# A change to a kernel

A Trainium2 kernel in raw Bass. Each change is traced through the code before it is run; then its result is given, and at the end why.

## The inputs

From the reference program:

~~~python
D_MODEL = 1024
BATCH = 1
SEQ = 1024
DEPTH = 2
DEC_BATCH = 8
DEC_SEQ = 1
PAST_LEN = 256
PAGE_SIZE = 128
N_A_LAYERS = DEPTH // 2
N_B_LAYERS = DEPTH - N_A_LAYERS
EXPAND = 2
D_INNER = EXPAND * D_MODEL
HEADDIM_A = 64
N_HEADS_A = D_INNER // HEADDIM_A
D_STATE = 128
N_GROUPS_A = 8
HEADS_PER_GROUP = N_HEADS_A // N_GROUPS_A
CONV_W = 4
CONV_DIM = D_INNER + 2 * N_GROUPS_A * D_STATE
IN_PROJ_A = D_INNER + CONV_DIM + N_HEADS_A
SSD_CHUNK = 128
DT_MIN = 0.001
DT_MAX = 0.1
HEAD_DIM_B = 64
N_HEADS_B = D_MODEL // (2 * HEAD_DIM_B)
QK_WIDTH_B = N_HEADS_B * 2 * HEAD_DIM_B
V_WIDTH_B = N_HEADS_B * 2 * HEAD_DIM_B
Q_BLOCK = 128
ROPE_THETA = 10000.0
D_FF = 4 * D_MODEL
DN_ALPHA = (2 * DEPTH) ** 0.25
DN_BETA = (8 * DEPTH) ** -0.25
LN_EPS = 1e-5
RMS_EPS = 1e-5
kernel_name = 'yoco_mamba2_diffattn_step'
~~~

The reference program's inputs, by name, type and shape:

~~~text
x_prompt: float32 [1, 1024, 1024]
x_sample: float32 [8, 1, 1024]
state_conv: float32 [1, 8, 3, 4096]
state_ssm: float32 [1, 8, 32, 64, 128]
cache_k: float32 [20, 128, 8, 2, 64]
cache_v: float32 [20, 128, 8, 128]
page_table: int32 [8, 2]
w_in_a: float32 [1, 1024, 6176]
conv_w_a: float32 [1, 4, 4096]
conv_b_a: float32 [1, 4096]
dt_bias_a: float32 [1, 32]
a_log_a: float32 [1, 32]
d_skip_a: float32 [1, 32]
norm_a: float32 [1, 2048]
w_out_a: float32 [1, 2048, 1024]
w_kv: float32 [1024, 2048]
w_q_b: float32 [1, 1024, 1024]
lambda_q1_b: float32 [1, 64]
lambda_k1_b: float32 [1, 64]
lambda_q2_b: float32 [1, 64]
lambda_k2_b: float32 [1, 64]
subln_b: float32 [1, 128]
w_o_b: float32 [1, 1024, 1024]
w_up: float32 [2, 1024, 4096]
w_down: float32 [2, 4096, 1024]
ln_g: float32 [2, 2, 1024]
ln_b: float32 [2, 2, 1024]
~~~

## The kernel

This version passes the check below. Parts that the changes do not touch are left out, as marked.

~~~python
import math
from contextlib import ExitStack
import numpy as np
import concourse.bass as bass
from concourse import mybir
F32 = mybir.dt.float32
F32R = mybir.dt.float32r
BF16 = mybir.dt.bfloat16
I32 = mybir.dt.int32
ALU = mybir.AluOpType
ACT = mybir.ActivationFunctionType
AX = mybir.AxisListType
P = 128
D = 1024
SEQ = 1024
NB = 8
T = SEQ + NB
NCH = 3
CW = T // NCH
KD = D // P
D_INNER = 2048
GN = 1024
HEADS_A = 32
GROUPS = 8
R = HEADS_A // GROUPS
CHUNK = 128
CHUNKS = SEQ // CHUNK
CONV_DIM = D_INNER + 2 * GN
# ... lines 29 to 31 left out
D_FF = 4096
PAST = 256
PAGES = PAST // P
PHYS = NB * PAGES * 5 // 4
ALPHA = 4.0 ** 0.25
# ... lines 37 to 39 left out
FFB = D_FF // 512
MIX_HEAD_JOBS, MIX_HEAD_UNITS = 6, 6
MIX_JOBS, MIX_UNITS = 4 + 8 + 2, 4 + 2 + 2
ATT_JOBS, ATT_UNITS = 3 + 8, 3 + 1
MLP_JOBS, MLP_UNITS = FFB * 12, FFB * 8
J_MIX, U_MIX = 1, 1
J_MLP0, U_MLP0 = J_MIX + GROUPS * MIX_JOBS, U_MIX + GROUPS * MIX_UNITS
J_ATT, U_ATT = J_MLP0 + MLP_JOBS, U_MLP0 + MLP_UNITS
J_MLP1, U_MLP1 = J_ATT + HEADS_B * ATT_JOBS, U_ATT + HEADS_B * ATT_UNITS
# ... lines 49 to 57 stand in the diff
        self.j, self.u = job0, unit0
        self.i, self.dj, self.du = i, jobs, units
    def job(self, n=1):
        j = self.i * self.dj + self.j
        self.j += n
        return j + 1, 3 * j
    def unit(self):
        u = self.u
        self.u += 1
        return u % 2, self.i * self.du + u + 1
def program(nc, a, o):
    with ExitStack() as ctx:
        def sb(name, shape, dt=F32, into=None):
            return (into or ctx).enter_context(nc.sbuf_tensor(name, shape, dt))
        def sem(name):
            return ctx.enter_context(nc.semaphore(name))
        xh = sb("xh", [P, KD, T], F32R)
        xl = sb("xl", [P, KD, T], F32R)
        acc = sb("acc", [P, KD, T])
# ... lines 77 to 81 left out
        wh, wl = [wh0, wh1], [wl0, wl1]
        ident = sb("ident", [P, P])
        ones = sb("ones", [P, 3, P])
# ... lines 85 to 90 stand in the diff
        xbc = sb("xbc", [P, 4, T], F32, m)
        zs = sb("zs", [P, 2, T], F32, m)
# ... lines 93 to 106 left out
        scv = sb("scv", [P, 4, 3, NB], F32, m)
        pall = sb("pall", [P, GROUPS, 24], F32, m)
        pg = sb("pg", [P, 24], F32, m)
        cnew = sb("cnew", [P, 4, 11], F32, m)
# ... lines 111 to 117 stand in the diff
        m.close()
        m = ctx.enter_context(ExitStack())
        dtx = sb("dtx", [HEADS_A, T + NB], F32, m)
        dtt = sb("dtt", [HEADS_A, T], F32, m)
        scanm = sb("scanm", [HEADS_A, T], F32, m)
# ... lines 123 to 128 stand in the diff
        ah = sb("ah", [P, 1, T], F32R, m)
        al = sb("al", [P, 1, T], F32R, m)
        ob = sb("ob", [P, T], F32, m)
# ... lines 132 to 139 left out
        pp = sb("pp", [P, 2048], F32, m)
# ... lines 141 to 149 left out
        subg = sb("subg", [P, 1], F32, m)
# ... lines 151 to 156 left out
        ssc = sb("ssc", [P, PAGES, 2, NB], F32, m)
        wsm = sb("wsm", [P, 3, NB], F32, m)
        m.close()
        m = ctx.enter_context(ExitStack())
# ... lines 161 to 170 stand in the diff
        csd = nc.dram_tensor("csd", [2, HEADS_A, T + NB], F32, kind="Internal").ap()
        kgat = nc.dram_tensor("kgat", [NB * PAGES, P, D], F32, kind="Internal").ap()
        vgat = nc.dram_tensor("vgat", [NB * PAGES, P, D], F32, kind="Internal").ap()
        raw_in = [sem("raw_in0"), sem("raw_in1")]
        w_split = sem("w_split")
        unit_begun = sem("unit_begun")
        chunk_full = sem("chunk_full")
        bank_free = [sem(f"bank_free{c}") for c in range(NCH)]
        names = """const_in attc_in x_in x_hi x_ready outs ptab_in gathered
            dt_raw dt_abs dt_exp dt_soft a_neg cs_hi cs_lo cs_stored tok_ps tok_cp end_ps cd_done dte_arg dte_exp tok_done
# ... lines 181 to 193 stand in the diff
        def _(sp):
            for u in range(2):
                sp.dma_start(wraw[:, u], a["wstream"][u]).then_inc(raw_in[u], 16)
            sp.dma_start(acc[:], a["xT"]).then_inc(s["x_in"], 16)
            for dst, name in ((ident, "ident"), (ones, "ones"), (lnp, "lnp"), (row127, "row127"),
                              (capm, "capm"), (pall, "par"), (a32, "a32"), (scanm, "scanm")):
                sp.dma_start(dst[:], a[name]).then_inc(s["const_in"], 16)
# ... lines 201 to 207 left out
            sp.wait_ge(s["outs"], 16 * N_OUTS)
        @block.gpsimd
        def _(pool):
            def split(slot, loaded, begun):
                pool.wait_ge(raw_in[slot], loaded)
                if begun is not None:
                    pool.wait_ge(unit_begun, begun)
                nc.gpsimd.tensor_tensor(wh[slot][:].rearrange("p k m -> p (k m)"), wraw[:, slot].rearrange("p k m -> p (k m)"),
                                        one[:].to_broadcast([P, 8 * P]), ALU.mult)
                pool.drain()
                nc.gpsimd.tensor_tensor(wl[slot][:], wraw[:, slot], wh[slot][:].bitcast(F32),
                                        ALU.subtract).then_inc(w_split, 1)
# ... lines 220 to 228 left out
        def _(pe):
# ... lines 230 to 241 left out
            def unit(at):
                slot, nth = at.unit()
                pe.wait_ge(w_split, nth)
                return slot
            def jobs(at, n, kt, rh, rlo):
                for j in range(n):
                    if (j * kt) % 8 == 0:
                        slot = unit(at)
                    credits, done = at.job()
                    for c in range(NCH):
                        chunk_of((slot, credits, done), c, j % (8 // kt), kt, rh, rlo)
            pe.wait_ge(s["x_ready"], KD)
# ... lines 254 to 258 left out
            for k, src in enumerate((cs, dtx)):
                for c in range(CHUNKS):
                    last = nc.tensor.transpose(aux[:, 0, (k * CHUNKS + c) * HEADS_A:(k * CHUNKS + c + 1) * HEADS_A],
                                               src[:, c * CHUNK:(c + 1) * CHUNK], ident[0:HEADS_A, 0:HEADS_A])
            last.then_inc(s["tok_ps"], 1)
# ... lines 264 to 279 stand in the diff
                    slot = unit(at)
                outs = []
                def out_jobs(first):
                    for j in (first, first + 1):
# ... lines 284 to 286 left out
                        credits, done = at.job()
# ... lines 288 to 293 left out
                for c in range(CHUNKS):
                    cols = slice(c * CHUNK, (c + 1) * CHUNK)
# ... lines 296 to 323 left out
                    mm(aux[:, 3, 256:512], bt[:], xe[:], start=True, stop=True).then_inc(s["ssd_b"], 1)
                    if c == S_STEP:
                        for t in range(2):
                            last = mm(aux[:, 4, t * 16:t * 16 + 16], selt[:, t], csg[:, SEQ:SEQ + 16], start=True, stop=True)
                        last.then_inc(s["bcs_full"], 1)
                    if S_STEP < c <= S_STEP + 4:
# ... lines 330 to 334 left out
                        for b in range(4):
                            col = SEQ + 4 * (k // 2) + b
                            last = mm(aux[:, 4, b * 128:(b + 1) * 128], xbc[:, 2 + k % 2, col:col + 1].to_broadcast([P, P]),
                                      ident[:], start=True, stop=True)
                        last.then_inc(s["bc_full"], 1)
            at = Place(J_MIX, U_MIX)
            project_group(at, 0, False)
            scan_group(at, 0, False)
            with pe.Fori(1, GROUPS) as n:
# ... lines 344 to 371 stand in the diff
                    down(at, 0, (hb + 2 * i) * 12 + 12)
                    up(at)
                    down(at, 1, (hb + 2 * i) * 12 + 24)
                at = Place(j0 + 4 + 24 * (FFB // 2 - 1), u0 + 4 + 16 * (FFB // 2 - 1))
# ... lines 376 to 381 left out
            def perm_of(nth):
                pe.wait_ge(s["raw_full"], nth)
                for c in range(NCH):
                    last = mm(aux[:, 2 + c, 0:CW], perm[:], raw[:, c * CW:(c + 1) * CW], start=True, stop=True)
                last.then_inc(s["perm_full"], 1)
            def project_head(at, n, new, fin):
# ... lines 388 to 396 left out
                if fin:
# ... lines 398 to 402 left out
                    last.then_inc(s["srow_full"], 1)
# ... lines 404 to 413 left out
                if fin:
                    pe.wait_ge(s["wsm_ready"], p + 1)
                    pe.wait_ge(s["pv_in"], 16 * p + 16)
                    for b in range(NB):
                        for g in range(PAGES):
                            last = mm(aux[:, 1, 32 + b:33 + b], past[:, b * PAGES + g], wsm[:, g, b:b + 1],
                                      start=(g == 0), stop=(g == PAGES - 1))
                    last.then_inc(s["so_full"], 1)
                if new:
# ... lines 423 to 431 stand in the diff
                        last = nc.tensor.transpose(aux[:, 3 + c // 4, (c % 4) * 128:(c % 4) * 128 + 128],
                                                   raw[:, c * 128:(c + 1) * 128], ident[:])
                    last.then_inc(s["vt_ps"], 1)
                if fin:
                    pe.wait_ge(s["a_lo"], p + 1)
                    jobs(at, 8, 1, ah, al)
            def attend(n):
                def scores(i):
                    rows = slice(i * 128, (i + 1) * 128)
                    width = (i + 1) * 128
                    for m_ in range(2):
# ... lines 443 to 455 left out
                        last.then_inc(s["s_full"], 1)
                def turn(i):
                    pe.wait_ge(s["w_ready"], 8 * n + i + 1)
                    for k in range(i + 1):
                        last = nc.tensor.transpose(jb[:, k // 4, (k % 4) * 128:(k % 4) * 128 + 128],
                                                   pp[:, k * 128:(k + 1) * 128], ident[:])
                    last.then_inc(s["wt_ps"], 1)
                def values(i):
                    pe.wait_ge(s["wt_ready"], 8 * n + i + 1)
                    for k in range(i + 1):
                        for p, (vv, ww) in enumerate(((vth, wth), (vtl, wth), (vth, wtl))):
                            last = mm(jb[:, 2, 0:128], vv[:, k], ww[:, k], start=(k == 0 and p == 0),
                                      stop=(k == i and p == 2))
                    last.then_inc(s["pv_full"], 1)
                pe.wait_ge(s["vt_ready"], n + 1)
                scores(0)
                for i in range(8):
                    if i < 7:
                        scores(i + 1)
                    if i:
                        values(i - 1)
# ... lines 477 to 483 stand in the diff
            attend(0)
            with pe.Fori(1, HEADS_B) as n:
                at = Place(J_ATT + 3 - ATT_JOBS, U_ATT + 3 - ATT_UNITS, n, ATT_JOBS, ATT_UNITS)
# ... lines 487 to 493 left out
        def _(act):
            af = nc.scalar.activation
            for b in range(NCH):
                act.sem_inc(bank_free[b], 1)
# ... lines 498 to 501 left out
            act.dma_start(o["conv_old"], a["conv_keep"]).then_inc(s["outs"], 16)
# ... lines 503 to 516 left out
            af(dtt[:], dtt[:], ACT.Ln, bias=1.0).then_inc(s["dt_exp"], 1)
            act.wait_ge(s["dt_soft"], 1)
            af(csh[:], cs[:], ACT.Copy).then_inc(s["cs_hi"], 1)
            act.wait_ge(s["tok_ps"], 1)
            af(tok[:, 0:2], aux[:, 0].rearrange("p (k c h) -> p k c h", k=2, c=CHUNKS), ACT.Copy).then_inc(s["tok_cp"], 1)
# ... lines 522 to 530 left out
            def take(c, done, dst, func, **kw):
                act.wait_ge(chunk_full, done + c + 1)
                af(dst, jb[:, c, 0:CW], func, **kw).then_inc(bank_free[c], 1)
            def norm_sums(p):
                for t in range(2):
                    act.wait_ge(s["yg_ready"], 2 * p + t + 1)
# ... lines 537 to 543 stand in the diff
                    af(yh[:, t], y[:, t], ACT.Copy).then_inc(s["y_hi"], 1)
            def project_group(at, n, fin):
                if fin:
                    norm_sums(n - 1)
                    act.wait_ge(s["ssd_b"], 8 * n)
                    act.wait_ge(s["s_out"], 32 * n)
# ... lines 550 to 552 left out
                for t in range(4):
                    _, done = at.job()
# ... lines 555 to 559 left out
                    if t == 0 and fin:
                        act.wait_ge(s["cnew_out"], 16 * n)
                    af(cnew[:, t], pre[:, t % 2, 4 + SEQ - 3:4 + T], ACT.Copy).then_inc(s["pre_full"], 1)
                    if t == 0 and fin:
# ... lines 564 to 570 stand in the diff
            def scan_group(at, n, out):
                if out:
                    at.job(8)
# ... lines 574 to 577 left out
                for c in range(CHUNKS):
# ... lines 579 to 581 left out
                    af(bt[:], aux[:, 2, 256:384], ACT.Copy).then_inc(s["bt_ready"], 1)
                    act.wait_ge(s["d_ready"], x + 1)
                    af(dm[:, 0], dm[:, 0], ACT.Exp).then_inc(s["e_ready"], 1)
                    for t, zc in Z_FILL.get(c, ()):
                        if zc == 0:
                            _, done = at.job()
# ... lines 588 to 597 left out
                    if c == S_STEP:
# ... lines 599 to 601 left out
                        af(dts[:], v[:, :, 8:16], ACT.Copy).then_inc(s["dec_ready"], 1)
                    if c == 7:
                        act.wait_ge(s["s_new"], n + 1)
                        for t in range(2):
                            act.dma_start(o["ssm_s"][:, bass.ds(2 * n + t, 1)].rearrange("p a b n -> p (a b) n"),
                                          pre[:, t, 4:4 + SEQ].rearrange("p (b n) -> p b n", b=NB)).then_inc(s["s_out"], 16)
                act.wait_ge(s["h_done"], 8 * n + 8)
                act.dma_start(o["ssm_p"][:, bass.ds(n, 1)].rearrange("p a q -> p (a q)"), hst[:]).then_inc(s["h_out"], 16)
# ... lines 610 to 612 left out
            with act.Fori(1, GROUPS) as n:
                at = Place(J_MIX + 6 - MIX_JOBS, 0, n, MIX_JOBS, 0)
                project_group(at, n, True)
                scan_group(at, n, True)
            norm_sums(GROUPS - 1)
# ... lines 618 to 654 stand in the diff
                    at.job(8)
                    act.wait_ge(s["relu_done"], hb + 2 * i + 1)
                    up(at, 0, hb + 2 * i + 2)
                    at.job(8)
                    act.wait_ge(s["relu_done"], hb + 2 * i + 2)
                up(Place(j0 + 4 + 24 * (FFB // 2 - 1), 0), 1, hb + FFB - 1)
            act.wait_ge(s["h_out"], 16 * GROUPS)
            act.wait_ge(s["s_out"], 32 * GROUPS)
            act.wait_ge(s["cnew_out"], 16 * GROUPS)
# ... lines 664 to 670 stand in the diff
            act.dma_start(lamv[:], a["lamv"].partition_broadcast(P)).then_inc(s["attc_in"], 16)
            act.wait_ge(s["gathered"], 16 * 2 * NB * PAGES)
            act.wait_ge(s["lam_sum"], 1)
            af(lam[:, 0:2], lam[:, 0:2], ACT.Exp).then_inc(s["lam_exp"], 1)
            def project_head(at, n, new, fin):
                p = n - 1
                if new:
                    _, done = at.job()
# ... lines 679 to 684 left out
                if new:
                    act.wait_ge(s["rope_done"], 2 * n + 1)
                    af(qh[:], rot[:], ACT.Copy).then_inc(s["qk_hi"], 1)
# ... lines 688 to 691 left out
                if new:
                    _, done = at.job()
# ... lines 694 to 697 left out
                    af(kh[:], rot[:], ACT.Copy).then_inc(s["qk_hi"], 1)
                    act.dma_start(o["kT"][:, bass.ds(n, 1)].rearrange("p a t -> p (a t)"), rot[:]).then_inc(s["k_out"], 16)
                if fin:
                    act.wait_ge(s["o_smp"], p + 1)
                    af(pp[:, 0:T], ob[:], ACT.Square).then_inc(s["osq_done"], 1)
                if new:
                    _, done = at.job()
# ... lines 705 to 711 stand in the diff
                    act.drain().then_inc(s["raw_v"], 1)
                    act.wait_ge(s["raw_v"], n + 1)
                    act.dma_start(o["vT"][:, bass.ds(n, 1)].rearrange("p a t -> p (a t)"), raw[:]).then_inc(s["v_out"], 16)
                    act.wait_ge(s["vt_ps"], n + 1)
                    af(vth[:], aux[:, 3:5].rearrange("p a (b c) -> p (a b) c", b=4), ACT.Copy).then_inc(s["vt_hi"], 1)
                if fin:
                    act.wait_ge(s["on_ready"], p + 1)
                    af(ah[:, 0], ob[:], ACT.Copy).then_inc(s["a_hi"], 1)
                    at.job(8)
            def attend(n):
                act.dma_start(past[:], kgat[:, :, bass.ds(n * P, P)].rearrange("g t d -> t g d")).then_inc(s["pk_in"], 16)
                def output(i):
                    act.wait_ge(s["pv_full"], 8 * n + i + 1)
                    af(ob[:, i * 128:(i + 1) * 128], jb[:, 2, 0:128], ACT.Copy).then_inc(s["o_ready"], 1)
# ... lines 726 to 760 left out
        def _(dve):
            tt, ts, stt = nc.vector.tensor_tensor, nc.vector.tensor_scalar, nc.vector.scalar_tensor_tensor
            drain = dve.drain
            def f(ap):
                return ap.bitcast(F32)
# ... lines 766 to 787 left out
            tt(csl[:], cs[:], f(csh[:]), ALU.subtract).then_inc(s["cs_lo"], 1)
# ... lines 789 to 794 left out
            def add_job(at, k):
                _, done = at.job()
                for c in range(NCH):
                    cols = slice(c * CW, (c + 1) * CW)
                    dve.wait_ge(chunk_full, done + c + 1)
                    tt(acc[:, k, cols], jb[:, c, 0:CW], acc[:, k, cols], ALU.add).then_inc(bank_free[c], 1)
            def accumulate(at):
# ... lines 802 to 807 stand in the diff
                w = lambda k: pg[:, 4 * t + k:4 * t + k + 1]
                ts(ct[:], src[:, 4:4 + T], w(3), pg[:, 16 + t:17 + t], ALU.mult, ALU.add)
# ... lines 810 to 818 left out
            def gate(p):
                for t in range(2):
                    tt(y[:, t], y[:, t], zs[:, t], ALU.mult)
                    drain().then_inc(s["yg_ready"], 1)
# ... lines 823 to 834 stand in the diff
                    dve.wait_ge(s["y_hi"], 2 * p + t + 1)
                    tt(yl[:, t], y[:, t], f(yh[:, t]), ALU.subtract).then_inc(s["y_lo"], 1)
            def project_group(n, fin):
                if fin:
                    gate(n - 1)
                nc.vector.tensor_copy(pg[:], pall[:, bass.ds(n, 1)].rearrange("p a k -> p (a k)"))
                drain()
                dve.wait_ge(s["scv_in"], 16 * n + 16)
# ... lines 843 to 851 stand in the diff
            two = lambda ap: ap.rearrange("p (t l) -> p t l", t=2)
            b4 = lambda ap: ap.unsqueeze(2).to_broadcast([P, 4, P])
# ... lines 854 to 926 left out
            with dve.Fori(1, GROUPS) as n:
                at = Place(J_MIX + 6 + 4 - MIX_JOBS, 0, n, MIX_JOBS, 0)
# ... lines 929 to 984 stand in the diff
                    down(at)
                    up(at, 0, hb + 2 * i + 2)
                    down(at)
# ... lines 988 to 994 stand in the diff
            dve.wait_ge(s["attc_in"], 16 * N_ATTC)
            tt(lamv[:, 0:2], lamv[:, 0:2], lamv[:, 2:4], ALU.mult)
            drain()
            nc.vector.tensor_reduce(lam[:, 0:2], lamv[:, 0:2], AX.X, ALU.add)
# ... lines 999 to 1007 left out
            cv = lambda ap: ap.rearrange("p (c w) -> p c w", c=NCH)
# ... lines 1009 to 1022 left out
            def project_head(at, n, new, fin):
# ... lines 1024 to 1063 left out
                if fin:
                    dve.wait_ge(s["o_ready"], 8 * p + 8)
                    if new:
                        rope(n, 1)
# ... lines 1068 to 1082 stand in the diff
                    tt(vtl[:], aux[:, 3:5].rearrange("p a (b c) -> p (a b) c", b=4), f(vth[:]), ALU.subtract)
                    drain().then_inc(s["vt_ready"], 1)
                if fin:
# ... lines 1086 to 1092 stand in the diff
                    tt(wtl[:, 0:i + 1], jb[:, 0:2].rearrange("p a (b c) -> p (a b) c", b=4)[:, 0:i + 1],
                       f(wth[:, 0:i + 1]), ALU.subtract)
                    drain().then_inc(s["wt_ready"], 1)
                for i in range(8):
                    width = (i + 1) * 128
                    for m_ in range(2):
                        e = 16 * n + 2 * i + m_
                        dve.wait_ge(s["s_full"], e + 1)
                        src = aux[:, 2 * m_:2 * m_ + 2].rearrange("p a b -> p (a b)")[:, 0:width]
                        nc.vector.tensor_reduce(st[:, 6 + m_:7 + m_], src, AX.X, ALU.max)
                        drain()
                        ts(st[:, m_:m_ + 1], st[:, 6 + m_:7 + m_], -SCALE, None, ALU.mult).then_inc(s["nmax_ready"], 1)
# ... lines 1105 to 1132 left out
    at = [0]
# ... lines 1134 to 1152 left out
        up = _tiles(w_up[layer])
# ... lines 1154 to 1176 left out
        order = [[2 * g, 2 * g + 1, 16 + g, 24 + g] for g in range(GROUPS)]
# ... lines 1178 to 1188 left out
    a32 = np.zeros((HEADS_A, 4), np.float32)
# ... lines 1190 to 1192 left out
    lnp = np.stack([f("ln_g").reshape(4, D), f("ln_b").reshape(4, D)], 1)
# ... lines 1194 to 1201 left out
    ones = np.zeros((P, 3, P), np.float32)
# ... lines 1203 to 1218 left out
    inv = (np.float32(10000.0) ** (-np.arange(half, dtype=np.float32) / half)).astype(np.float32)
# ... lines 1220 to 1257 left out
    new = np.zeros((CONV_DIM // P, P, 11), np.float32)
# ... lines 1259 to 1261 left out
    new = new.reshape(CONV_DIM, 11)
# ... lines 1263 to 1271 left out
~~~

## The check

Each version is built for the chip and then run in the instruction-level simulator with its race detector on. The run must end, and the outputs must be finite and agree with the reference within bounds. A version can fail by a data race, a semaphore race, a deadlock, NaN or inf, wrong values, a read of memory that it has not written, or a refusal by the build. The simulator fills memory that was never written with NaN and refuses most reads of bytes that still belong to an earlier tile. The race detector takes semaphore waits and drains, with what follows from them, as order. Queue order serves between TensorE's matmuls and transposes, except in the row-tile case below; on another engine it does not order a compute instruction's write after an earlier compute instruction's read, whatever the distance. It also counts as data races, when nothing orders them, two engines on one PSUM bank and 32-partition quadrant, reads included; two matmuls from different row tiles of one tiling mode into one bank and quadrant; and two Pool instructions in which different Q7 cores both read or both write the same 16 partitions, the cores being counted from each operand's start partition. A wait on an engine's compute instruction covers its earlier compute instructions. Most reads of SBUF or PSUM bytes last written under another tensor's name are refused, padding included.

## Change 1, to the kernel above

~~~diff
--- before.py
+++ after.py
@@ -49,9 +49,11 @@
 UNITS = U_MLP1 + MLP_UNITS
 Z_FILL = {3: ((0, 0),), 4: ((0, 1), (0, 2)), 5: ((1, 0),), 6: ((1, 1),), 7: ((1, 2),)}
 S_STEP = 2
+UP_ORDER = [(j, c) for j in range(4) for c in range(NCH)]
+UP_ORDER_AFTER_NORM = [(j, c) for c in range(NCH) for j in range(2)] + UP_ORDER[6:]
 N_CONST = 9
 N_ATTC = 8
-N_OUTS = 1 + KD
+N_OUTS = 1 + NCH
 class Place:
     def __init__(self, job0, unit0, i=0, jobs=0, units=0):
         assert units % 2 == 0
@@ -85,6 +87,7 @@
         lnp = sb("lnp", [P, 4, 2, KD])
         eps = sb("eps", [P, 1])
         one = sb("one", [P, 1])
+        rstd = sb("rstd", [P, 2, 9])
         m = ctx.enter_context(ExitStack())
         yh = sb("yh", [P, 2, T], F32R, m)
         yl = sb("yl", [P, 2, T], F32R, m)
@@ -111,7 +114,6 @@
         dec = sb("dec", [P, 2, 8], F32, m)
         dts = sb("dts", [P, 2, 8], F32, m)
         xdt = sb("xdt", [P, 2, 8], F32, m)
-        a32 = sb("a32", [HEADS_A, 4], F32, m)
         ct = sb("ct", [P, T], F32, m)
         st2 = sb("st2", [P, 512], F32, m)
         gn = sb("gn", [P, 2], F32, m)
@@ -123,6 +125,7 @@
         cs = sb("cs", [HEADS_A, T + NB], F32, m)
         csh = sb("csh", [HEADS_A, T + NB], F32R, m)
         csl = sb("csl", [HEADS_A, T + NB], F32R, m)
+        a32 = sb("a32", [HEADS_A, 4], F32, m)
         row127 = sb("row127", [P, P], F32, m)
         m.close()
         m = ctx.enter_context(ExitStack())
@@ -161,10 +164,10 @@
         hh = [sb(f"hh{b}", [P, 4, T], F32R, m) for b in range(2)]
         hl = [sb(f"hl{b}", [P, 4, T], F32R, m) for b in range(2)]
         rl = sb("rl", [P, 4, CW], F32, m)
+        ln0 = sb("ln0", [P, T], F32, m)
         m.close()
         m = ctx.enter_context(ExitStack())
-        ln0 = sb("ln0", [P, T], F32, m)
-        lnq = sb("lnq", [P, 2, T], F32, m)
+        lnq = sb("lnq", [P, 2, KD, CW], F32, m)
         m.close()
         jb = ctx.enter_context(nc.psum_tensor("jb", [P, NCH, 512], F32))
         aux = ctx.enter_context(nc.psum_tensor("aux", [P, 5, 512], F32))
@@ -181,13 +184,13 @@
             sel_done par_half csg_in scv_in cnew_full cnew_out pre_full conv_done tanh_done xbc_done z_full z_done bc_full bc_used a_hi a_lo
             h_zero ssd_in ssd_off ssd_b bt_ready e2_ready d_ready e_ready m_ready h_done h_out
             s_in bcs_full dec_ready bb_full cb_full s_new s_out
-            yg_ready sq_done sq_sum rms_full rms_sqrt yn_ready y_hi y_lo
+            yg_ready sq_done sq_sum rms_full rms_sqrt rms_inv rms_scale yn_ready y_hi y_lo
             relu_done h_sq h_ready
-            ln_sum ln_mu ln_cent ln_sq ln_add ln_var ln_std ln_norm ln_aff ln_hi ln_lo
+            ln_sum ln_mu ln_cent ln_sq ln_add ln_var ln_std ln_inv ln_scale ln_norm ln_hi ln_lo
             lam_sum lam_exp lam_done raw_full perm_full rope_done qk_hi qk_lo k_out raw_v vt_ps vt_hi vt_ready v_out
             s_full nmax_ready p_ready w_ready wt_ps wt_hi wt_ready pv_full o_ready
             qb_full pk_in ssc_ready qkn_ready srow_full snm_ready sexp_ready sp_ready wsm_full wsm_ready pv_in so_full o_smp
-            osq_done orms_full orms_sqrt on_ready""".split()
+            osq_done orms_full orms_sqrt orms_inv orms_scale on_ready""".split()
         s = {n: sem(n) for n in names}
         block = ctx.enter_context(nc.Block())
         @block.sync
@@ -264,16 +267,27 @@
             pe.wait_ge(s["tok_cp"], 1)
             mm(aux[:, 1, 0:256], row127[:], tok[:, 0].rearrange("p c h -> p (c h)"), start=True,
                stop=True).then_inc(s["end_ps"], 1)
-            def rms(p, full, summed, src, k):
+            def rms_sums(p, full, summed, src, k):
                 pe.wait_ge(s[summed], p + 1)
-                for c in range(NCH):
-                    last = mm(aux[:, c, 0:CW], ones[:, k], src[:, c * CW:(c + 1) * CW], start=True, stop=True)
+                for b in range(9):
+                    t0 = min(b * P, T - P)
+                    last = mm(aux[:, 0, b:b + 1], src[:, t0:t0 + P], ones[:, k, 0:1], start=True, stop=True)
                 last.then_inc(s[full], 1)
+            def rms_spread(p, scale, inv):
+                pe.wait_ge(s[inv], p + 1)
+                for b in range(9):
+                    first = 0 if b < 8 else P - NB
+                    last = mm(aux[:, b // 4, (b % 4) * P:(b % 4) * P + P - first],
+                              rstd[:, 1, b:b + 1].to_broadcast([P, P]), ident[:, first:P], start=True, stop=True)
+                last.then_inc(s[scale], 1)
             def project_group(at, n, fin):
                 jobs(at, 1, KD, xh, xl)
                 if fin:
-                    rms(n - 1, "rms_full", "sq_sum", zs[:, 0], 1)
-                jobs(at, 3, KD, xh, xl)
+                    rms_sums(n - 1, "rms_full", "sq_sum", zs[:, 0], 1)
+                jobs(at, 1, KD, xh, xl)
+                if fin:
+                    rms_spread(n - 1, "rms_scale", "rms_inv")
+                jobs(at, 2, KD, xh, xl)
             def scan_group(at, n, out):
                 if out:
                     pe.wait_ge(s["y_lo"], 2 * n)
@@ -344,28 +358,64 @@
                 at = Place(J_MIX + 6 - MIX_JOBS, U_MIX + 6 - MIX_UNITS, n, MIX_JOBS, MIX_UNITS)
                 project_group(at, n, True)
                 scan_group(at, n, True)
-            rms(GROUPS - 1, "rms_full", "sq_sum", zs[:, 0], 1)
+            rms_sums(GROUPS - 1, "rms_full", "sq_sum", zs[:, 0], 1)
+            rms_spread(GROUPS - 1, "rms_scale", "rms_inv")
             pe.wait_ge(s["y_lo"], 2 * GROUPS)
             jobs(Place(J_MLP0 - 8, U_MLP0 - 2), 8, 2, yh, yl)
+            blocks = ((0, 0), (P, 0), (CW - P, 3 * P - CW))
             def layer_norm(l):
-                pe.wait_ge(s["ln_sum"], l + 1)
                 for c in range(NCH):
-                    last = mm(aux[:, c, 0:CW], ones[:, 0], ln0[:, c * CW:(c + 1) * CW], start=True, stop=True)
-                last.then_inc(s["ln_mu"], 1)
-                pe.wait_ge(s["ln_add"], 8 * l + 8)
+                    pe.wait_ge(s["ln_sum"], 3 * l + c + 1)
+                    mm(aux[:, c, 0:CW], ones[:, 0], ln0[:, c * CW:(c + 1) * CW], start=True, stop=True).then_inc(s["ln_mu"], 1)
+                def variance(c):
+                    pe.wait_ge(s["ln_add"], 3 * l + c + 1)
+                    for b, (t0, _) in enumerate(blocks):
+                        for k in range(4):
+                            last = mm(aux[:, c, 500 + b:501 + b], lnq[:, c % 2, k, t0:t0 + P], ones[:, 0, 0:1],
+                                      start=(k == 0), stop=(k == 3))
+                    last.then_inc(s["ln_var"], 1)
+                def spread(c):
+                    pe.wait_ge(s["ln_inv"], 3 * l + c + 1)
+                    for b, (t0, skip) in enumerate(blocks):
+                        last = mm(aux[:, c, t0 + skip:t0 + P], rstd[:, 1, 3 * c + b:3 * c + b + 1].to_broadcast([P, P]),
+                                  ident[:, skip:P], start=True, stop=True)
+                    last.then_inc(s["ln_scale"], 1)
+                variance(0)
+                spread(0)
+                variance(1)
+                spread(1)
+                variance(2)
+                spread(2)
+            def jobs_after_norm(at, l):
+                slots = []
+                credits, _ = at.job(2)
                 for c in range(NCH):
-                    last = mm(aux[:, c, 0:CW], ones[:, 0], ln0[:, c * CW:(c + 1) * CW], start=True, stop=True)
-                last.then_inc(s["ln_var"], 1)
+                    pe.wait_ge(s["ln_lo"], 3 * l + c + 1)
+                    for j in range(2):
+                        if c == 0:
+                            slots.append(unit(at))
+                        slot = slots[j]
+                        bank = (2 * c + j) % 3
+                        pe.wait_ge(bank_free[bank], credits + (2 * c + j) // 3)
+                        cols = slice(c * CW, (c + 1) * CW)
+                        for k in range(KD):
+                            for w, x, p in ((wh, xh, 0), (wh, xl, 1), (wl, xh, 2)):
+                                last = mm(jb[:, bank, 0:CW], w[slot][:, k], x[:, k, cols],
+                                          start=(k == 0 and p == 0), stop=(k == KD - 1 and p == 2))
+                                if k == 0 and p == 0 and (c, j) in ((0, 0), (2, 1)):
+                                    last.then_inc(unit_begun, 1)
+                        last.then_inc(chunk_full, 1)
             def mlp(layer):
                 j0, u0 = ((J_MLP0, U_MLP0), (J_MLP1, U_MLP1))[layer]
-                pe.wait_ge(s["ln_lo"], 8 * (2 * layer + 1))
                 hb = layer * FFB
                 def up(at):
                     jobs(at, 4, KD, xh, xl)
                 def down(at, b, nth):
                     pe.wait_ge(s["h_ready"], nth)
                     jobs(at, 8, 4, hh[b], hl[b])
-                up(Place(j0, u0))
+                at = Place(j0, u0)
+                jobs_after_norm(at, 2 * layer)
+                jobs(at, 2, KD, xh, xl)
                 with pe.Fori(0, FFB // 2 - 1) as i:
                     at = Place(j0 + 4, u0 + 4, i, 24, 16)
                     up(at)
@@ -423,9 +473,12 @@
                     vp = (unit(at), *at.job())
                     chunk_of(vp, 0, 0, KD, xh, xl)
                 if fin:
-                    rms(p, "orms_full", "osq_done", pp, 2)
+                    rms_sums(p, "orms_full", "osq_done", pp, 2)
                 if new:
                     chunk_of(vp, 1, 0, KD, xh, xl)
+                if fin:
+                    rms_spread(p, "orms_scale", "orms_inv")
+                if new:
                     chunk_of(vp, 2, 0, KD, xh, xl)
                     pe.wait_ge(s["raw_v"], n + 1)
                     for c in range(8):
@@ -477,7 +530,7 @@
                     turn(i)
                 values(7)
                 pe.wait_ge(s["o_ready"], 8 * n + 8)
-            pe.wait_ge(s["ln_lo"], 16)
+            pe.wait_ge(s["ln_lo"], 6)
             pe.wait_ge(s["attc_in"], 16 * N_ATTC)
             at = Place(J_ATT, U_ATT)
             project_head(at, 0, True, False)
@@ -537,7 +590,7 @@
                     af(zs[:, t], y[:, t], ACT.Square).then_inc(s["sq_done"], 1)
             def norm_root(p):
                 act.wait_ge(s["rms_full"], p + 1)
-                af(zs[:, 1].rearrange("p (c w) -> p c w", c=NCH), aux[:, 0:3, 0:CW], ACT.Sqrt, bias=eps[:]).then_inc(s["rms_sqrt"], 1)
+                af(rstd[:, 0], aux[:, 0, 0:9], ACT.Sqrt, bias=eps[:]).then_inc(s["rms_sqrt"], 1)
             def norm_hi(p):
                 for t in range(2):
                     act.wait_ge(s["yn_ready"], 2 * p + t + 1)
@@ -564,7 +617,7 @@
                         norm_root(n - 1)
                     act.wait_ge(s["conv_done"], 4 * n + t + 1)
                     af(pre[:, t % 2, 4:4 + T], ct[:], ACT.Tanh).then_inc(s["tanh_done"], 1)
-                    if t == 0 and fin:
+                    if t == 1 and fin:
                         norm_hi(n - 1)
                 act.wait_ge(s["pre_full"], 4 * n + 4)
                 act.dma_start(o["conv_new"][:, bass.ds(n, 1)].rearrange("p a t k -> p (a t) k"), cnew[:]).then_inc(s["cnew_out"], 16)
@@ -618,37 +671,47 @@
             norm_root(GROUPS - 1)
             norm_hi(GROUPS - 1)
             def layer_norm(l):
-                for k in range(KD):
-                    act.wait_ge(s["ln_cent"], 8 * l + k + 1)
-                    if k >= 2:
-                        act.wait_ge(s["ln_add"], 8 * l + k - 1)
-                    af(lnq[:, k % 2], acc[:, k], ACT.Square).then_inc(s["ln_sq"], 1)
-                act.wait_ge(s["ln_var"], l + 1)
-                af(lnq[:, 0].rearrange("p (c w) -> p c w", c=NCH), aux[:, 0:3, 0:CW], ACT.Sqrt, bias=eps[:]).then_inc(s["ln_std"], 1)
-                for k in range(KD):
-                    act.wait_ge(s["ln_norm"], 8 * l + k + 1)
-                    af(acc[:, k], acc[:, k], ACT.Identity, scale=lnp[:, l, 0, k:k + 1], bias=lnp[:, l, 1, k:k + 1]).then_inc(s["ln_aff"], 1)
-                    if l < 3:
-                        act.drain()
-                        af(xh[:, k], acc[:, k], ACT.Copy).then_inc(s["ln_hi"], 1)
-                    else:
-                        act.wait_ge(s["ln_aff"], 8 * l + k + 1)
-                        act.dma_start(o["yT"][:, k], acc[:, k]).then_inc(s["outs"], 16)
+                def squares(c, g):
+                    act.wait_ge(s["ln_cent"], 6 * l + 2 * c + g + 1)
+                    if c == 2:
+                        act.wait_ge(s["ln_var"], 3 * l + 1)
+                    af(lnq[:, c % 2, 4 * g:4 * g + 4], acc[:, 4 * g:4 * g + 4, c * CW:(c + 1) * CW], ACT.Square).then_inc(s["ln_sq"], 1)
+                def root(c):
+                    act.wait_ge(s["ln_var"], 3 * l + c + 1)
+                    af(rstd[:, 0, 3 * c:3 * c + 3], aux[:, c, 500:503], ACT.Sqrt, bias=eps[:]).then_inc(s["ln_std"], 1)
+                def shift(c):
+                    for k in range(KD):
+                        act.wait_ge(s["ln_norm"], 24 * l + 8 * c + k + 1)
+                        cols = slice(c * CW, (c + 1) * CW)
+                        dst = xh if l < 3 else acc
+                        af(dst[:, k, cols], acc[:, k, cols], ACT.Identity, bias=lnp[:, l, 1, k:k + 1]).then_inc(s["ln_hi"], 1)
+                    if l == 3:
+                        act.wait_ge(s["ln_hi"], 24 * l + 8 * c + 8)
+                        act.dma_start(o["yT"][:, :, c * CW:(c + 1) * CW], acc[:, :, c * CW:(c + 1) * CW]).then_inc(s["outs"], 16)
+                for c in (0, 1):
+                    for g in (0, 1):
+                        squares(c, g)
+                root(0)
+                root(1)
+                for g in (0, 1):
+                    squares(2, g)
+                root(2)
+                for c in range(NCH):
+                    shift(c)
             def mlp(layer):
                 j0 = (J_MLP0, J_MLP1)[layer]
                 hb = layer * FFB
-                def up(at, b, block_):
-                    for j in range(4):
-                        _, done = at.job()
-                        for c in range(NCH):
-                            e = block_ * 12 + j * 3 + c
-                            slot = (j * 3 + c) % 4
-                            if not isinstance(e, int) or e >= 4:
-                                act.wait_ge(s["h_ready"], e - 3)
-                            take(c, done, rl[:, slot], ACT.Relu)
-                            act.drain()
-                            af(hh[b][:, j, c * CW:(c + 1) * CW], rl[:, slot], ACT.Square).then_inc(s["h_sq"], 1)
-                up(Place(j0, 0), 0, hb)
+                def up(at, b, block_, order=UP_ORDER):
+                    _, done = at.job(4)
+                    for x, (j, c) in enumerate(order):
+                        e = block_ * 12 + x
+                        if not isinstance(e, int) or e >= 4:
+                            act.wait_ge(s["h_ready"], e - 3)
+                        act.wait_ge(chunk_full, done + x + 1)
+                        af(rl[:, x % 4], jb[:, x % 3, 0:CW], ACT.Relu).then_inc(bank_free[x % 3], 1)
+                        act.drain()
+                        af(hh[b][:, j, c * CW:(c + 1) * CW], rl[:, x % 4], ACT.Square).then_inc(s["h_sq"], 1)
+                up(Place(j0, 0), 0, hb, UP_ORDER_AFTER_NORM)
                 with act.Fori(0, FFB // 2 - 1) as i:
                     at = Place(j0 + 4, 0, i, 24, 0)
                     up(at, 1, hb + 2 * i + 1)
@@ -664,7 +727,7 @@
             layer_norm(0)
             mlp(0)
             layer_norm(1)
-            act.wait_ge(s["ln_lo"], 16)
+            act.wait_ge(s["ln_lo"], 6)
             for dst, name in ((cos, "cos"), (sin, "sin"), (perm, "perm"), (mbf, "mbf"), (subg, "subg"),
                               (half, "half"), (pair, "pair")):
                 act.dma_start(dst[:], a[name]).then_inc(s["attc_in"], 16)
@@ -705,7 +768,7 @@
                     take(0, done, raw[:, 0:CW], ACT.Copy)
                 if fin:
                     act.wait_ge(s["orms_full"], p + 1)
-                    af(pp[:, 0:T].rearrange("p (c w) -> p c w", c=NCH), aux[:, 0:3, 0:CW], ACT.Sqrt, bias=eps[:]).then_inc(s["orms_sqrt"], 1)
+                    af(rstd[:, 0], aux[:, 0, 0:9], ACT.Sqrt, bias=eps[:]).then_inc(s["orms_sqrt"], 1)
                 if new:
                     for c in (1, 2):
                         take(c, done, raw[:, c * CW:(c + 1) * CW], ACT.Copy)
@@ -802,6 +865,20 @@
                 for k in range(KD):
                     add_job(at, k)
                 drain()
+            def accumulate_last(at):
+                for k in range(KD):
+                    _, done = at.job()
+                    for c in range(NCH):
+                        cols = slice(c * CW, (c + 1) * CW)
+                        dve.wait_ge(chunk_full, done + c + 1)
+                        tt(acc[:, k, cols], jb[:, c, 0:CW], acc[:, k, cols], ALU.add).then_inc(bank_free[c], 1)
+                        drain()
+                        if k == 1:
+                            tt(ln0[:, cols], acc[:, 0, cols], acc[:, 1, cols], ALU.add)
+                        elif k > 1:
+                            last = tt(ln0[:, cols], ln0[:, cols], acc[:, k, cols], ALU.add)
+                            if k == KD - 1:
+                                last.then_inc(s["ln_sum"], 1)
             def conv(n, t):
                 dve.wait_ge(s["pre_full"], 4 * n + t + 1)
                 src = pre[:, t % 2]
@@ -823,12 +900,14 @@
                 dve.wait_ge(s["sq_done"], 2 * p + 2)
                 tt(zs[:, 0], zs[:, 0], zs[:, 1], ALU.add)
                 drain().then_inc(s["sq_sum"], 1)
+            def invert(p, root, inv):
+                dve.wait_ge(s[root], p + 1)
+                nc.vector.reciprocal(rstd[:, 1], rstd[:, 0])
+                drain().then_inc(s[inv], 1)
             def norm(p):
-                dve.wait_ge(s["rms_sqrt"], p + 1)
-                nc.vector.reciprocal(zs[:, 1], zs[:, 1])
-                drain()
+                dve.wait_ge(s["rms_scale"], p + 1)
                 for t in range(2):
-                    stt(y[:, t], y[:, t], gn[:, t:t + 1], zs[:, 1], ALU.mult, ALU.mult)
+                    stt(y[:, t], y[:, t], gn[:, t:t + 1], aux[:, 0:3].rearrange("p a b -> p (a b)")[:, 0:T], ALU.mult, ALU.mult)
                     drain().then_inc(s["yn_ready"], 1)
             def norm_lo(p):
                 for t in range(2):
@@ -843,9 +922,11 @@
                 for t in range(4):
                     conv(n, t)
                     if t == 0 and fin:
+                        invert(n - 1, "rms_sqrt", "rms_inv")
+                    if t == 1 and fin:
                         norm(n - 1)
                     silu(n, t)
-                    if t == 0 and fin:
+                    if t == 1 and fin:
                         norm_lo(n - 1)
             hd = lambda ap: ap.unsqueeze(2).to_broadcast([P, R, HD])
             v4 = lambda ap: ap.rearrange("p (r q) -> p r q", r=R)
@@ -929,56 +1010,74 @@
                 project_group(n, True)
                 scan_group(at, n, True)
             gate(GROUPS - 1)
+            invert(GROUPS - 1, "rms_sqrt", "rms_inv")
             norm(GROUPS - 1)
             norm_lo(GROUPS - 1)
-            accumulate(Place(J_MLP0 - 8, 0))
+            dve.wait_ge(s["h_out"], 16 * GROUPS)
+            dve.wait_ge(s["cnew_out"], 16 * GROUPS)
+            dve.wait_ge(s["s_out"], 32 * GROUPS)
+            accumulate_last(Place(J_MLP0 - 8, 0))
             def layer_norm(l):
-                tt(ln0[:], acc[:, 0], acc[:, 1], ALU.add)
-                for k in range(2, KD):
+                def centre(c):
+                    dve.wait_ge(s["ln_mu"], 3 * l + c + 1)
+                    for g in (0, 1):
+                        v = acc[:, 4 * g:4 * g + 4, c * CW:(c + 1) * CW]
+                        tt(v, v, aux[:, c, 0:CW].unsqueeze(1).to_broadcast([P, 4, CW]), ALU.subtract).then_inc(s["ln_cent"], 1)
+                def add_squares(c):
+                    dve.wait_ge(s["ln_sq"], 6 * l + 2 * c + 2)
+                    tt(lnq[:, c % 2, 0:4], lnq[:, c % 2, 0:4], lnq[:, c % 2, 4:8], ALU.add).then_inc(s["ln_add"], 1)
+                def invert_root(c):
+                    dve.wait_ge(s["ln_std"], 3 * l + c + 1)
+                    nc.vector.reciprocal(rstd[:, 1, 3 * c:3 * c + 3], rstd[:, 0, 3 * c:3 * c + 3]).then_inc(s["ln_inv"], 1)
+                def scale(c):
+                    dve.wait_ge(s["ln_scale"], 3 * l + c + 1)
+                    for k in range(KD):
+                        v = acc[:, k, c * CW:(c + 1) * CW]
+                        stt(v, v, lnp[:, l, 0, k:k + 1], aux[:, c, 0:CW], ALU.mult, ALU.mult).then_inc(s["ln_norm"], 1)
+                def low(c):
+                    if l < 3:
+                        for k in range(KD):
+                            cols = slice(c * CW, (c + 1) * CW)
+                            dve.wait_ge(s["ln_hi"], 24 * l + 8 * c + k + 1)
+                            last = stt(xl[:, k, cols], acc[:, k, cols], lnp[:, l, 1, k:k + 1], f(xh[:, k, cols]), ALU.add, ALU.subtract)
+                        last.then_inc(s["ln_lo"], 1)
+                drain()
+                centre(0)
+                centre(1)
+                add_squares(0)
+                centre(2)
+                invert_root(0)
+                add_squares(1)
+                drain()
+                scale(0)
+                invert_root(1)
+                add_squares(2)
+                low(0)
+                scale(1)
+                invert_root(2)
+                low(1)
+                scale(2)
+                low(2)
+                if l < 3:
                     drain()
-                    tt(ln0[:], ln0[:], acc[:, k], ALU.add)
-                drain().then_inc(s["ln_sum"], 1)
-                dve.wait_ge(s["ln_mu"], l + 1)
-                cv = lambda ap: ap.rearrange("p (c w) -> p c w", c=NCH)
-                for k in range(KD):
-                    tt(cv(acc[:, k]), cv(acc[:, k]), aux[:, 0:3, 0:CW], ALU.subtract).then_inc(s["ln_cent"], 1)
-                for k in range(KD):
-                    dve.wait_ge(s["ln_sq"], 8 * l + k + 1)
-                    if k == 0:
-                        nc.vector.tensor_copy(ln0[:], lnq[:, 0])
-                    else:
-                        tt(ln0[:], ln0[:], lnq[:, k % 2], ALU.add)
-                    drain().then_inc(s["ln_add"], 1)
-                dve.wait_ge(s["ln_std"], l + 1)
-                nc.vector.reciprocal(lnq[:, 1], lnq[:, 0])
-                drain()
-                for k in range(KD):
-                    tt(acc[:, k], acc[:, k], lnq[:, 1], ALU.mult).then_inc(s["ln_norm"], 1)
-                if l < 3:
                     for k in range(KD):
-                        dve.wait_ge(s["ln_hi"], 8 * l + k + 1)
-                        tt(xl[:, k], acc[:, k], f(xh[:, k]), ALU.subtract)
-                        drain().then_inc(s["ln_lo"], 1)
-                        ts(acc[:, k], acc[:, k], ALPHA, None, ALU.mult)
+                        ts(acc[:, k], acc[:, k], lnp[:, l, 1, k:k + 1], ALPHA, ALU.add, ALU.mult)
                     drain()
             def mlp(layer):
                 j0 = (J_MLP0, J_MLP1)[layer]
                 hb = layer * FFB
-                def up(at, b, block_):
+                def up(at, b, block_, order=UP_ORDER):
                     at.job(4)
-                    for j in range(4):
-                        for c in range(NCH):
-                            e = block_ * 12 + j * 3 + c
-                            slot = (j * 3 + c) % 4
-                            dve.wait_ge(s["h_sq"], e + 1)
-                            tt(rl[:, slot], rl[:, slot], rl[:, slot], ALU.mult)
-                            drain()
-                            tt(hl[b][:, j, c * CW:(c + 1) * CW], rl[:, slot], f(hh[b][:, j, c * CW:(c + 1) * CW]),
-                               ALU.subtract).then_inc(s["h_ready"], 1)
+                    for x, (j, c) in enumerate(order):
+                        cols = slice(c * CW, (c + 1) * CW)
+                        dve.wait_ge(s["h_sq"], block_ * 12 + x + 1)
+                        tt(rl[:, x % 4], rl[:, x % 4], rl[:, x % 4], ALU.mult)
+                        drain()
+                        tt(hl[b][:, j, cols], rl[:, x % 4], f(hh[b][:, j, cols]), ALU.subtract).then_inc(s["h_ready"], 1)
                 def down(at):
                     accumulate(at)
                     drain().then_inc(s["relu_done"], 1)
-                up(Place(j0, 0), 0, hb)
+                up(Place(j0, 0), 0, hb, UP_ORDER_AFTER_NORM)
                 with dve.Fori(0, FFB // 2 - 1) as i:
                     at = Place(j0 + 4, 0, i, 24, 0)
                     up(at, 1, hb + 2 * i + 1)
@@ -988,7 +1087,7 @@
                 at = Place(j0 + 4 + 24 * (FFB // 2 - 1), 0)
                 up(at, 1, hb + FFB - 1)
                 down(at)
-                down(at)
+                accumulate_last(at)
             layer_norm(0)
             mlp(0)
             layer_norm(1)
@@ -1068,15 +1167,14 @@
                     dve.wait_ge(s["so_full"], p + 1)
                     tt(ob[:, SEQ:T], aux[:, 1, 32:40], smp[:, 2], ALU.add)
                     drain().then_inc(s["o_smp"], 1)
+                    invert(p, "orms_sqrt", "orms_inv")
                 if new:
                     at.job(3)
                     dve.wait_ge(s["raw_v"], n + 1)
                     nc.vector.tensor_copy(smp[:, 2], raw[:, SEQ:T])
                 if fin:
-                    dve.wait_ge(s["orms_sqrt"], p + 1)
-                    nc.vector.reciprocal(pp[:, 0:T], pp[:, 0:T])
-                    drain()
-                    stt(ob[:], ob[:], subg[:, 0:1], pp[:, 0:T], ALU.mult, ALU.mult)
+                    dve.wait_ge(s["orms_scale"], p + 1)
+                    stt(ob[:], ob[:], subg[:, 0:1], aux[:, 0:3].rearrange("p a b -> p (a b)")[:, 0:T], ALU.mult, ALU.mult)
                     drain().then_inc(s["on_ready"], 1)
                 if new:
                     dve.wait_ge(s["vt_hi"], n + 1)
@@ -1086,7 +1184,10 @@
                     dve.wait_ge(s["a_hi"], p + 1)
                     tt(al[:, 0], ob[:], f(ah[:, 0]), ALU.subtract)
                     drain().then_inc(s["a_lo"], 1)
-                    accumulate(at)
+                    if new:
+                        accumulate(at)
+                    else:
+                        accumulate_last(at)
             def attend(n):
                 def low(i):
                     dve.wait_ge(s["wt_hi"], 8 * n + i + 1)
~~~

### Trace

**Step 1. The diff, hunk by hunk.**
- Constants: adds `UP_ORDER`, `UP_ORDER_AFTER_NORM`; `N_OUTS` becomes 1 + NCH = 4.
- SBUF: adds `rstd` [P,2,9]; moves `a32` into the prelude region, `ln0` behind `rl`; `lnq` becomes [P,2,8,344].
- Semaphores: adds `rms_inv`, `rms_scale`, `ln_inv`, `ln_scale`, `orms_inv`, `orms_scale`; drops `ln_aff`.
- PE: `rms` splits into `rms_sums` (aux bank 0, columns 0..8) and `rms_spread` (aux banks 0..2). `layer_norm` goes per chunk; `jobs_after_norm` opens each MLP; `ln_lo` targets become 3 per norm.
- ACT: roots go into `rstd`; `norm_hi` moves to t == 1; `squares`/`root`/`shift`; `up` takes an order.
- DVE: adds `accumulate_last`, `invert`; norm reads PSUM; new `layer_norm`; `up` takes an order; the last `down(at)` of `mlp` and the last head's `accumulate` become `accumulate_last`.

**Step 2. Does rms_sums/rms_spread give the same row?** For b = 8, t0 = min(1024, 904) = 904, so rows 120..127 of column 8 are tokens 1024..1031. `rms_spread` uses `first` = 120, writing 8 columns at aux[:, 2, 0:8] from `ident[:, 120:128]`. For b = 7 the output is bank 1, columns 384..511. The flattened `[:, 0:T]` of aux[:, 0:3] is exactly 512 + 512 + 8. Each `stt` has one PSUM input, which VectorE allows. Values hold, provided all columns of `ones[:, k]` are equal; the lines that fill it are left out.

**Step 3. Order in project_group.** Could the three engines wait in a ring? PE: job 0, sums, job 1, then `wait_ge(rms_inv)`. ACT at t = 0: `norm_root`, then tanh. DVE at t = 0: conv, `invert`, silu. At t = 1 DVE runs `norm`, waiting for `rms_scale`, which PE posts without needing tanh of t = 1; ACT's `norm_hi` follows tanh 1 and `norm_lo` follows silu 1. No ring. Overwriting aux in the scan comes after `pe.wait_ge(s["y_lo"], 2 * n)`, so the DVE reads are finished. The head version is similar: chunk 1, then a wait on `orms_inv`, which needs only ACT's root and DVE's invert, both ahead of `raw_v`.

**Step 4. Regions.** `lnq` is 2*8*344*4 = 22016 bytes, covering `hh0` (16512) and part of `hh1`. ACT's first square waits for `ln_cent`, behind `ln_mu`, behind all PE down matmuls. `ln0` sits at 4*16512 + 5504 = 71552, clear of `hh`, `hl`, `rl`. In the mixer region it meets buffers whose declarations are left out; the waits on `h_out`, `cnew_out`, `s_out` cover the outgoing DMAs. In the attention region, which buffer lies there and whether `k_out`/`v_out` were waited for stands in left-out lines. `a32` at offset 24896 lies under `xbc[:, 2]`; its readers are left out. Net global growth is small.

**Step 5. layer_norm, first norm.** Bank c holds means in 0..343 and variances at 500..502. `variance(c)` waits for `ln_add`, which follows `centre(c)` through `ln_cent` and `ln_sq`, so no engine shares the bank. Its groups run one after another, so each start clears only finished bits. `spread` blocks: (0,0), (128,0), (216,40), the last writing 256..343 from 88 identity columns. Slab lnq[:, 0] is reused for c = 2 after `ln_var` 1.
Could it stall? DVE: centre 0, 1, add 0, centre 2, invert 0, add 1, scale 0, invert 1, add 2, low 0. ACT: squares 0, 1, root 0, root 1, squares 2, root 2, shift. Root 1 needs add 1, done before; squares 2 needs `ln_var` 1 and centre 2; `low(0)` needs shift 0 after root 2, which needs add 2 (already issued) and `ln_inv` 2 (invert 1, issued). The norm completes. The `drain()` before `scale(0)` orders it after the centring writes; `low` reads `acc` after `ln_hi`, which stands behind `ln_norm`.

**Step 6. jobs_after_norm against ACT.** x = 2c + j; PE bank (2c + j) % 3 and ACT bank x % 3 agree, credits rise by x // 3, and the six chunks make two jobs. From x = 6, (2,0) has bank 0 = c. `unit_begun` rises at (0,0), when the unit before is finished, and at (2,1), when slot[0]'s last product is finished. The second slot's `w_split` needs only the first rise. Consistent.

**Step 7. Counts of accumulate_last.** `ln_sum` rises once per chunk at k = 7, three per norm, matching 3l + c + 1. Each read of `ln0` is separated from its earlier write by drains. What went with the removed line, though? `down` is `accumulate(at)` then `drain().then_inc(s["relu_done"], 1)`, and `accumulate_last` increments only `bank_free` and `ln_sum`.

**Step 8. relu_done by hand.** FFB = 4096 / 512 = 8. DVE in layer 0: Fori(0, 3), two `down` per trip = 6; then one `down(at)` = 7; then `accumulate_last(at)` = still 7. Before the change it ended at 8.
ACT, layer 0 waits `hb + 2 * i + 1` and `hb + 2 * i + 2` with hb = 0: 1, 2, 3, 4, 5, 6. All are met.
ACT, layer 1 has hb = 1 * FFB = 8. Trip i = 0: `up(at, 1, 9)`, then `act.wait_ge(s["relu_done"], hb + 2 * i + 1)` = 9. DVE in layer 1, trip 0: `up(at, 1, 9)`, `down(at)` takes relu_done from 7 to 8, then `up(at, 0, 10)` waits for `h_sq` ≥ 10*12 + 0 + 1 = 121.

**Step 9. Can anything lift it to 9?** The next increment is the second `down` of that trip, placed after DVE's `up(at, 0, 10)`. That `up` needs `h_sq` 121 from ACT's `up(at, 0, hb + 2 * i + 2)`, placed after ACT's wait for 9. `h_sq` so far is 10 blocks of 12 = 120. ACT waits for DVE and DVE waits for ACT. PE cannot help: it increments neither semaphore. No printed line increments `relu_done` elsewhere, and the old count of 8 matched hb = 8 exactly.

**Step 10. Weighing.** The missing increment at the end of layer 0's MLP is certain on every schedule and stops the second MLP at its first trip. The only earlier doubt is an ordering of `ln0` against a left-out attention buffer, merely possible. The forecast is a deadlock, with ACT held at relu_done ≥ 9 while the value is 8 and DVE held at h_sq ≥ 121.

Verdict before the run: it deadlocks (chance of passing: 3 in 100).

### Result

The version deadlocked.

~~~text
DeadlockException: Deadlock detected!
simulate(): machine quiescent with 42 timeline(s) still parked — deadlock:
  core 0 I-126: parked on SemWait { wait: SyncWait { sync_type: semaphore, id: 103, ant_name: Some("unit_begun"), wait_mode: sem_ge_reg, wait_value: None, wait_reg: Some("Pool_tmp_123") }, receive_overhead_ns: 35 }
  core 0 I-13826: parked on SemWait { wait: SyncWait { sync_type: semaphore, id: 176, ant_name: Some("h_sq"), wait_mode: sem_ge_reg, wait_value: None, wait_reg: Some("DVE_tmp_13823") }, receive_overhead_ns: 7 }
  core 0 I-14286: parked on SemWait { wait: SyncWait { sync_type: semaphore, id: 102, ant_name: Some("w_split"), wait_mode: sem_ge_reg, wait_value: None, wait_reg: Some("SP_tmp_74") }, receive_overhead_ns: 0 }
  core 0 I-14365: parked on SemWait { wait: SyncWait { sync_type: semaphore, id: 175, ant_name: Some("relu_done"), wait_mode: sem_ge_reg, wait_value: None, wait_reg: Some("Activation_tmp_10527") }, receive_overhead_ns: 4 }
  core 0 I-7224: parked on SemWait { wait: SyncWait { sync_type: semaphore, id: 105, ant_name: Some("bank_free0"), wait_mode: sem_ge_reg, wait_value: None, wait_reg: Some("PE_tmp_7221") }, receive_overhead_ns: 29 }
[cut]
~~~

## Trying a fix

Steps 7 to 9 found this fault: I-14365 is ACT parked on `relu_done`, needing 9 with 8 given, and I-13826 is DVE parked on `h_sq` for 121. The message hides both targets in registers and is cut. The closing `accumulate_last(at)` in `mlp` needs the increment back.

~~~diff
--- before.py
+++ after.py
@@ -1089,4 +1089,5 @@
                 down(at)
                 accumulate_last(at)
+                drain().then_inc(s["relu_done"], 1)
             layer_norm(0)
             mlp(0)
~~~

Layer 0 again ends with `relu_done` at 8, so the first `down` of layer 1 gives the 9 that ACT awaits. All increments come from DVE in order, and `ln_sum` keeps three per norm. No space is added. The remaining risk is what the deadlock hid: a count in the second MLP and last norm. The printed counts there agree, so a pass is likely. Chance of passing: 83 in 100.

The patched version passed the check.

The run confirms that the missing increment was the whole obstacle to passing: no second fault showed behind the deadlock. The patch cures the fault and keeps every part of the change; the restored `drain()` stands just ahead of the one that opens DVE's `layer_norm`. The pass does not prove the left-out attention lines under `ln0` by reading, and the patched version was not run on a chip.

## Why change 1 failed

The rule is that a wait's target must be reachable by increments that do not themselves stand behind that wait. It comes from the code. Before the change the closing `down(at)` made each MLP layer add exactly FFB to the count, which is what the base `hb = layer * FFB` assumes. A chip would hang as well (not run): the Trainium skill's page "Debugging Trainium Hangs" lists unsatisfiable semaphore waits as a cause.

The trace in hindsight. Steps 7 to 9 decided it, and each recounts correctly.

Step 2 rested on the left-out filling of `ones`; step 4 on left-out readers of `a32` and an unnamed buffer under `ln0` in the attention region. Step 6 took the Pool's `begun` targets from unseen calls. Step 10 calls the ordering of `ln0` the only earlier doubt, which is false: steps 2 and 4 had also left open the columns of `ones` and the readers of `a32`. The deadlock alone does not settle the columns of `ones`. The patched version leaves those lines as they were and passes, so the check finds no fault there; that does not settle the chip.

To carry over. When a helper that contains a semaphore increment is replaced at a call site, recount that semaphore's total and compare it with every later wait on it, those with a per-layer base such as `hb` included, carrying the count into the second layer.
